# A change to a kernel

A Trainium2 kernel in raw Bass. Each change is traced through the code before it is run; then its result is given, and at the end why.

## The inputs

From the reference program:

~~~python
D_MODEL = 2048
BATCH = 1
SEQ = 256
DEPTH = 1
MOBA_HEADS = 8
MOBA_HEAD_DIM = 128
MOBA_WIDTH = MOBA_HEADS * MOBA_HEAD_DIM
MOBA_BLOCK = 256
MOBA_TOPK = 3
MOBA_Q_CHUNK = 64
PARTIAL_ROPE_DIM = MOBA_HEAD_DIM // 4
MLA_HEADS = 8
MLA_NOPE_DIM = 128
MLA_ROPE_DIM = 64
MLA_V_DIM = 128
MLA_Q_RANK = 512
MLA_KV_RANK = 256
MLA_WIDTH = MLA_HEADS * MLA_V_DIM
MLA_Q_BLOCK = 128
ROPE_THETA = 500000.0
D_FF = -(-8 * D_MODEL // (3 * 256)) * 256
EPS = 1e-6
N_BRANCHES = 2
IN_SIZES = (MOBA_WIDTH, MOBA_WIDTH, MOBA_WIDTH, MLA_Q_RANK, MLA_KV_RANK, MLA_ROPE_DIM, N_BRANCHES * D_MODEL)
IN_COLS = sum(IN_SIZES)
GLA_HEADS = 4
GLA_DK = 128
GLA_DV = 256
GLA_RANK = 16
GLA_TAU = 16.0
GLA_CHUNK = 64
DIFF_HEADS = 4
DIFF_DQK = 128
DIFF_DV = 2 * DIFF_DQK
Q_BLOCK = 128
D_FF_2 = 5632
CONV_W = 3
GLA_QK = GLA_HEADS * GLA_DK
GLA_V = GLA_HEADS * GLA_DV
DIFF_QK = DIFF_HEADS * 2 * DIFF_DQK
DIFF_V = DIFF_HEADS * DIFF_DV
MIX_WIDTH = GLA_V + DIFF_V
IN_COLS_2 = sum(IN_SPLITS)
def setup_inputs(seed=0):
    out = dict(first_inputs(seed))
    for name, value in second_inputs(seed + 1).items():
        if name != "x":
            out[name + "_2"] = value
    return out
def setup_inputs(seed=0):
    import zlib
    import numpy as np
    out = dict(_drawn_inputs(seed))
    spreads = {}
    factors = {'attn_norm': 5.311,
     'q_norm': 8.0,
     'kv_norm': 8.0,
     'b_alpha_2': 2.754,
     'lambda_q1_2': 8.0,
     'conv_b_2': 4.983,
     'ffn_norm': 8.0}
    for name, (base, spread) in spreads.items():
        noise = np.random.default_rng([zlib.crc32(name.encode()), seed]).standard_normal(out[name].shape)
        drawn = base * np.exp(spread * noise) if base else spread * noise
        out[name] = __import__('jax').numpy.asarray(drawn.astype(out[name].dtype))
    for name, factor in factors.items():
        out[name] = (out[name] * factor).astype(out[name].dtype)
    return out
~~~

## The kernel

This version passes the check below. Parts that the changes do not touch are left out, as marked.

~~~python
from contextlib import ExitStack
import numpy as np
import concourse.bass as bass
from concourse import mybir
F32 = mybir.dt.float32
F32R = mybir.dt.float32r
I32 = mybir.dt.int32
U16 = mybir.dt.uint16
ALU = mybir.AluOpType
ACT = mybir.ActivationFunctionType
AX = mybir.AxisListType
ds = bass.ds
P = 128
TT = 2
T = P * TT
W = 512
CK = 2
# ... lines 18 to 22 left out
D = 2048
KD = D // P
DT = D // W
# ... lines 26 to 30 left out
MH, MD = 8, 128
NOPE, ROPE, QR, KVR = 128, 64, 512, 256
MROPE = 32
QKV = 3 * MH * MD
C_CQ = QKV
C_CKV = C_CQ + QR
W_CKV = KVR + ROPE
C_GATE = C_CKV + W_CKV
UQ = MH * (NOPE + ROPE)
UKV = MH * (NOPE + MD)
THETA = 500000.0
GH, GK, GV, GR = 4, 128, 256, 16
# ... lines 43 to 48 stand in the diff
O2_ROWS = (8, 0, 12, 4)
PERIOD = 7
MOBA_FIRST, MLA_FIRST = 4, 4
GLA_FIRST, GLA_PERIOD = 6, 9
DIFF_FIRST = 48
# ... lines 54 to 56 left out
A0, E0, H0, B0, R0, M0 = 0, 8192, 22528, 26624, 34816, 47104
# ... lines 58 to 61 left out
S_K = dict(out=(0, 3, 5), ffn=(0, 2, 4), ffn2=(0, 3, 5))
S_AT = dict(out=(3, 1, 2), ffn=(0, 1, 2), ffn2=(0, 1, 2))
# ... lines 64 to 69 left out
F_FIRST = 1
# ... lines 71 to 85 left out
        at, start = 0, len(slots)
# ... lines 87 to 95 left out
class Count:
    def __init__(self, start, i=0, per=0):
        self.start, self.i, self.per = start, i, per
    def at(self, k):
        if self.per == 0 or (isinstance(self.i, int) and self.i == 0):
            return self.start + k
        return self.i * self.per + (self.start + k)
    def low(self, k):
        return self.start + k + (self.per * self.i if isinstance(self.i, int) else self.per)
class Chain:
    def __init__(self, eng, sem):
        self.eng, self.sem, self.base, self.k = eng, sem, 0, 0
# ... lines 108 to 126 left out
    yield 0
    if n > 1:
        with eng.Fori(1, n) as i:
            yield i
# ... lines 131 to 136 stand in the diff
    return w.rearrange("l (k p) n -> p (l k) n", p=P)
def two_blocks(nc, a, out):
    ctx = ExitStack()
    with ctx:
# ... lines 141 to 143 left out
        def sem(name):
            return ctx.enter_context(nc.semaphore(name))
        def at(name, word, shape, dt=F32):
            return nc.alloc_sbuf_tensor_at(name, [P] + shape, dt, offset=base + 4 * word)
        xa = [at("xa_hi", A0, [KD, T], F32R), at("xa_lo", A0 + 4096, [KD, T], F32R)]
        xb = [at("xb_hi", B0, [KD, T], F32R), at("xb_lo", B0 + 4096, [KD, T], F32R)]
        ff = [at("ff_hi", A0, [KF, T], F32R), at("ff_lo", A0 + KF * T, [KF, T], F32R)]
        ff_raw = at("ff_raw", A0, [KF, T])
        ff_lo = at("ff_in_place_lo", A0, [KF, T], F32R)
        ff_hi = at("ff_top_hi", A0 + KF * T, [KF, T], F32R)
        f0 = A0 + KF * T
        xf = at("xf", f0, [3, 2, 4, P], F32R)
        xf_raw = at("xf_raw", f0, [3, 2, 4, P])
        xo = at("xo", M0 + 2048, [1, 2, 4, P], F32R)
        xo_raw = at("xo_raw", M0 + 2048, [1, 2, 4, P])
# ... lines 159 to 162 left out
        td = at("td", B0, [2, 3, W], F32R)
        td_raw = at("td_raw", B0, [2, 3, W])
        ef = at("ef", B0 + 3072, [len(D_S), 2, 3, P], F32R)
        ef_raw = at("ef_raw", B0 + 3072, [len(D_S), 2, 3, P])
        ef4 = at("ef4", B0 + 3072, [len(D_S2), 2, 4, P], F32R)
        ef4_raw = at("ef4_raw", B0 + 3072, [len(D_S2), 2, 4, P])
        wf = at("wf", R0, [6, 2, CK, W], F32R)
        wf_raw = at("wf_raw", R0, [6, 2, CK, W])
        xin = at("xin", H0, [TT, D])
        hres = at("hres", H0, [TT, D])
        ct = [at("ct_hi", H0 + 1024, [6, T], F32R), at("ct_lo", H0 + 1024 + 6 * T, [6, T], F32R)]
        gates = at("gates", E0, [TT, 2 * D])
        qkv = at("qkv", E0 + 8192, [TT, QKV])
        qm = at("qm", E0 + 8192, [TT, UQ])
        kvm = at("kvm", E0 + 8192 + TT * UQ, [TT, UKV])
        proj2 = at("proj2", E0, [TT, IN2])
        g2bc = at("g2bc", E0 + 6144, [D])
        mres = at("mres", E0, [TT, D])
        frow = at("frow", B0, [TT, 2, W])
        tail_junk = at("tail_junk", B0 + 2048, [2, W])
        gfbc = at("gfbc", A0, [D])
        gf2bc = at("gf2bc", B0 + 3072, [D])
        sqx2 = at("sqx2", A0 + 2048, [TT, D])
# ... lines 186 to 190 left out
        m = M0
        stg = at("stg", m, [TT, W]); m += 1024
        planes = at("planes", m, [2, TT, W], U16)
        stg2 = at("stg2", m, [TT, W]); m += 1024
        dsum_d = at("dsum_d", m, [TT, W])
        tplanes = at("tplanes", m, [2, 4, T], U16)
# ... lines 197 to 205 left out
        cs = at("cs", m, [TT, 2, ROPE // 2]); m += 128
        causal = at("causal", m, [384]); m += 384
        kr = at("kr", m, [TT, ROPE]); m += 128
# ... lines 209 to 211 left out
        ang = at("ang", E0 + 512, [TT, 32])
        trn = at("trn", E0 + 640, [2, TT, 32])
        rnd = at("rnd", E0 + 768, [2, TT, 32])
        invf = at("invf", E0 + 896, [32])
        posi = at("posi", E0 + 960, [TT], I32)
# ... lines 217 to 222 stand in the diff
        krz = at("krz", E0 + 3072, [TT, 2, P])
        qrt = at("qrt", H0 + 2560, [MH // 2, T])
        krt = at("krt", H0 + 3584, [2, T])
        rope_t = [at(f"rope_t{j}", B0 + 2048 + 512 * j, [512]) for j in range(4)]
        dbias = at("dbias", E0 + TT * IN2, [384])
        lamr = at("lamr", E0 + TT * IN2 + 384, [4, P])
# ... lines 229 to 234 stand in the diff
        g_z = at("g_z", A0 + 512, [T])
        g_e = at("g_e", A0 + 768, [T])
        g_b = at("g_b", A0 + 1024, [T])
        g_at = at("g_at", A0 + 1280, [3, P])
        g_chunk = at("g_chunk", A0 + 1664, [T])
        walpha = at("walpha", A0 + 1920, [GH * GK])
        gat = at("gat", A0 + 2816, [T])
        g_x = at("g_x", A0 + 4096, [LEVELS, T])
        g_m = at("g_m", A0 + 6144, [LEVELS, P])
        o_strips = [proj2[:, :, c:c + W] for c in (C2["dv"], C2["gv"], C2["dv"] + W, C2["gv"] + W)]
        sig = proj2[:, :, 0:GH * GV]
# ... lines 246 to 271 left out
        turned = sem("turned")
# ... lines 273 to 302 left out
        var_ok = sem("var_ok")
        root_ok = sem("root_ok")
        rstd_ok = sem("rstd_ok")
        ang_ok = sem("ang_ok")
# ... lines 307 to 312 stand in the diff
        head_exp = sem("head_exp")
        head_probs = sem("head_probs")
        probs_turned = sem("probs_turned")
        probs_in = sem("probs_in")
# ... lines 317 to 357 left out
        w_in, w_in2 = rows_of(a["w_in"]), rows_of(a["w_in_2"])
# ... lines 359 to 362 left out
        PH = {}
# ... lines 364 to 384 left out
        for run, stages_of in enumerate((("out", "ffn", "down"), ("ffn2", "down2"))):
            tile0 = PH[stages_of[0]][1]
            for stage in stages_of:
                first = F_FIRST if stage == "ffn2" else 0
# ... lines 389 to 440 left out
        def halves_of(words):
            pairs_of = words.bitcast(U16).rearrange("p a (w h) -> p a w h", h=2)
            return [pairs_of[:, :, :, h] for h in range(2)]
# ... lines 444 to 450 left out
        def _(sp):
            def x_half(h):
                t, j = X_HALVES[h]
                sp.dma_start(xin[:, t, j * W:(j + 1) * W], a["x"][0][t * P:(t + 1) * P, j * W:(j + 1) * W])\
                    .then_inc(x_in[h], 16)
            def load(n, c, src):
                slot = (n.start + c) % RING
                if n.low(c) >= RING:
                    sp.wait_ge(lo_ready, n.at(c - RING + 1))
                w = src.shape[2]
                sp.dma_start(raw[:, slot, :, 0:w], src).then_inc(raw_in[slot], 16)
            def tile(n, c0, w, col, k, width=W):
                for c in range(k // CK):
                    load(n, c0 + c, w[:, CK * c:CK * c + CK, ds(col, width)])
            def plain(phase, w, col, k, n_pairs):
                n0 = PH[phase][0]
                per = 2 * k // CK
                for i in pairs(sp, n_pairs):
                    n = Count(n0, i, per)
                    if phase == "in2a":
                        for c in range(RING, k // CK):
                            load(n, c, w[:, CK * c:CK * c + CK, ds(col, W)])
                    elif phase == "qkv" and isinstance(i, int):
                        for c in range(k // CK):
                            for h in ((0,), (1,), (2, 3), (), (4, 5), (6, 7), (), ())[c]:
                                x_half(h)
                            if c == 0:
                                sp.dma_start(raw[:, n0 % RING, 0:1, :], w[:, 0:1, ds(col, W)]).then_inc(c0_in, 16)
                                sp.dma_start(raw[:, n0 % RING, 1:2, :], w[:, 1:2, ds(col, W)])\
                                    .then_inc(raw_in[n0 % RING], 16)
                                continue
                            load(n, c, w[:, CK * c:CK * c + CK, ds(col, W)])
                    else:
                        tile(n, 0, w, col + i * (2 * W), k)
                    tile(n, k // CK, w, (col + W) + i * (2 * W), k)
            def couple(phase, w1, w2, col1, col2, k, n_pairs):
                n0 = PH[phase][0]
                per = 2 * k // CK
                for i in pairs(sp, n_pairs):
# ... lines 490 to 504 stand in the diff
                if m:
                    sp.wait_ge(ff_out, m)
                sp.dma_start(tplanes[:, h, :, t * P:(t + 1) * P], planes[:, h, t, :], transpose=True)\
                    .then_inc(planes_turned, 16)
# ... lines 509 to 518 left out
            def pair_chunks(p):
                for k in range(p.nk):
                    for h in range(2):
                        c = p.chunk(k, h)
                        slot = f_slot[c]
                        if f_prev[c] is not None:
                            sp.wait_ge(f_used, f_prev[c] + 1)
                        else:
                            sp.wait_ge(lo_ready if slot < 2 else chunk_used, old_use(p, c))
                        w, col = {"out": (w_out, (2 * p.i + h) * W), "ffn": ((w_gate, w_up)[h], p.i * W), "down": (w_down, (2 * p.i + h) * W),
                                  "ffn2": (w_f2, h * DFF + p.i * W), "down2": (w_fo2, (2 * p.i + h) * W)}[p.stage]
                        sp.dma_start(wf_raw[:, slot, 1, :, :], w[:, CK * k:CK * k + CK, col:col + W])\
# ... lines 531 to 534 left out
            for c in range(RING):
                slot = (PH["in2a"][0] + c) % RING
                sp.wait_ge(f_used, last_in(slot // 2))
                sp.dma_start(raw[:, slot, :, :], w_in2[:, CK * c:CK * c + CK, 0:W]).then_inc(raw_in[slot], 16)
            plain("in2a", w_in2, 0, KD, 1)
            slot = PH["ga"][0] % RING
# ... lines 541 to 547 stand in the diff
                    col = j * W + i * (2 * W)
                    for c in range(KD // CK):
                        row = O2_ROWS[c // 2] + c % 2 * CK
                        load(n, j * KD // CK + c, w_o2[:, row:row + CK, ds(col, W)])
            couple("ffn2", w_f2, w_f2, 0, DFF, KD, F_FIRST)
# ... lines 553 to 555 left out
            for t in range(TT):
                for j in range(DT):
                    sp.wait_ge(fin_ok, DT * t + j + 1)
                    sp.dma_start(out[0, t * P:(t + 1) * P, j * W:(j + 1) * W],
                                 finals[j][:, t, :]).then_inc(out_done, 16)
            sp.wait_ge(out_done, 16 * DT * TT)
        @block.tensor
        def _(pe):
            def turn(item, src, pair, blocks=4, wait=True):
                if wait:
                    pe.wait_ge(staged, stages(item))
                for kb in range(blocks):
                    for t in range(TT):
                        last = nc.tensor.transpose(mis[pair][:, kb, t * P:(t + 1) * P],
                                                   src[:, t, kb * P:(kb + 1) * P], ident[:, :])
                last.then_inc(turned, 1)
            def tile(n, c0, k, x, tile_no, par, width=W, k0=0, sides=None, hook=None, beside=None):
                for c in range(k // CK):
                    if hook and c in hook:
                        hook[c]()
                    if beside is not None:
                        beside(c)
                    if c == 0 and tile_no.low(0) >= 2:
                        pe.wait_ge(acc_free[par], tile_no.at(0))
                    if sides is not None and c % 2 == 0:
                        pe.wait_ge(side, sides + c // 2 + 1)
                    slot = (n.start + c0 + c) % RING
                    pe.wait_ge(lo_ready, n.at(c0 + c + 1))
                    for kk in range(CK):
                        kb = c * CK + kk
                        for t in range(TT):
                            xh = x[0][:, k0 + kb, t * P:(t + 1) * P]
                            xl = x[1][:, k0 + kb, t * P:(t + 1) * P]
                            o = acc[par][:, t, 0:width]
                            wh, wl = hi[:, slot, kk, 0:width], lo[:, slot, kk, 0:width]
                            nc.tensor.matmul(o, xh, wh, start=kb == 0, stop=False)
                            nc.tensor.matmul(o, xh, wl, start=False, stop=False)
                            last = nc.tensor.matmul(o, xl, wh, start=False, stop=kb == k - 1)
                    last.then_inc(chunk_used, 1)
            def by_token(n, c0, k, x, tile_no, par, first, halves=None, side_of=None, hook=None, half_done=None):
# ... lines 596 to 622 left out
                for c in range(first):
                    chunk(c, (0, 1), True)
                for c in range(first, first + RING):
# ... lines 626 to 628 left out
                for c in range(first, first + RING):
                    chunk(c, (1,), True)
                for c in range(first + RING, last_c + 1):
# ... lines 632 to 634 left out
            def plain(phase, k, x, n_pairs, sides=None, item=None):
                n0, t0, _, per = PH[phase]
                with pe.Fori(0, n_pairs) as i:
                    n = Count(n0, i, 2 * per)
                    for j in range(2):
                        hook = None
                        if item is not None:
                            hook = {4: lambda j=j: turn(i * 2 + (item + j), stg, 0)}
                        tile(n, j * per, k, x, tiles_of(t0 + j, i, 2), (t0 + j) % 2,
                             sides=sides if j == 0 else None, hook=hook)
            def couple(phase, k, xs, n_pairs, hooks, sides=None, k0=(0, 0)):
                n0, t0, _, per = PH[phase]
                with pe.Fori(0, n_pairs) as i:
                    n = Count(n0, i, 2 * per)
                    for j in range(2):
                        tile(n, j * per, k, xs, tiles_of(t0 + j, i, 2), (t0 + j) % 2, k0=k0[j],
                             sides=sides if j == 0 else None,
# ... lines 652 to 658 stand in the diff
                        for x, src in enumerate((q, k)):
                            for t in range(TT):
                                last = nc.tensor.transpose(misf[s][:, x * T + t * P:x * T + (t + 1) * P],
                                                           src(n, s, t), ident[:, :])
                        last.then_inc(head_turned, 1)
                n = due(g, first, PERIOD, 2, GH)
                if n is not None:
                    if n:
                        pe.wait_ge(probs_in, head0 + 2 * n)
                    for s in range(2):
                        pe.wait_ge(head_qk, head0 + 2 * n + s + 1)
                        for t in range(TT):
                            o = misf[s][:, W + t * P:W + t * P + (t + 1) * P]
                            last = nc.tensor.matmul(o, b["qk"][s][:, 0, t * P:(t + 1) * P],
                                                    b["qk"][s][:, 1, 0:(t + 1) * P], start=True, stop=not rope)
# ... lines 674 to 676 left out
                        last.then_inc(head_scores, 1)
                n = due(g, first, PERIOD, PERIOD + 2, GH)
                if n is not None:
                    if values_in:
                        values_in(n)
                    for s in range(1 if diff else 2):
                        pe.wait_ge(probs_in, head0 + 2 * n + (2 if diff else s + 1))
                        if diff:
# ... lines 685 to 695 left out
                n = due(g, first, PERIOD, 6, GH)
                if n is not None:
                    for s in range(1 if diff else 2):
                        pe.wait_ge(head_probs, head0 + 2 * n + (2 if diff else s + 1))
# ... lines 700 to 702 left out
                        last.then_inc(probs_turned, 2 if diff else 1)
            def moba_steps(g):
                if g == MOBA_FIRST:
                    pe.wait_ge(roped, 1)
                attention_steps(g, MOBA_FIRST, 0, ab,
                                lambda n, s, t: qkv[:, t, (2 * n + s) * MD:(2 * n + s + 1) * MD],
                                lambda n, s, t: qkv[:, t, (MH + 2 * n + s) * MD:(MH + 2 * n + s + 1) * MD],
# ... lines 710 to 822 left out
            for i in pairs(pe, DT):
                n = Count(n0, i, 2 * per)
                if isinstance(i, int):
                    pe.wait_ge(y_done, MH)
                    tile(n, 0, 8, xb, tiles_of(t0), t0 % 2, beside=lambda c: mla_steps(4 * KD // CK + c))
                    pe.wait_ge(y_done, 2 * MH)
# ... lines 829 to 839 left out
            def touch(p, name, begun):
# ... lines 841 to 843 left out
                first = p is runs[p.run][0]
# ... lines 845 to 1027 left out
            def diff_steps(g):
                n = due(g, DIFF_FIRST, PERIOD, 0, GH)
                if n is not None:
                    if n == 0:
                        pe.wait_ge(gl_out, GH)
# ... lines 1033 to 1039 left out
            for j in range(NB):
                def beside(c, j=j):
                    gla_steps(j * per + c)
                    diff_steps(j * per + c)
                    if j == NB - 1 and c == 3:
                        pe.wait_ge(head_max, 2 * MH + 2 * GH)
# ... lines 1046 to 1072 left out
            def turn_half(m, pair):
                pe.wait_ge(staged, stages(i6 + m) - 1 + pair)
                src, done = ((stg, a_turned), (stg2, b_turned))[pair]
# ... lines 1076 to 1079 left out
                last.then_inc(done, 1)
# ... lines 1081 to 1122 left out
        def _(act):
# ... lines 1124 to 1136 left out
            def side_hi(item, dst, kb, gain=None, pair=0, blocks=4):
                act.wait_ge(turned, turns(item))
# ... lines 1139 to 1149 left out
            def ev(dst, par, scale, width=W):
                nc.scalar.activation(dst, acc[par][:, 0, 0:width], ACT.Copy, scale=scale)\
                    .then_inc(acc_free[par], 1)
            def square(src, dst, total):
                return nc.scalar.activation(dst, src, ACT.Square, accum_out=total)
            def half_hi(h, halves, dst, turned_ok, hi_ok, row):
                t, j = halves[h]
                act.wait_ge(turned_ok, h + 1)
                for q in range(4):
                    last = nc.scalar.activation(dst[0][:, 4 * j + q, t * P:(t + 1) * P],
                                                half_bank(h)[:, q * P:(q + 1) * P], ACT.Copy,
# ... lines 1161 to 1165 left out
            nc.scalar.activation(rs_tmp[:, 0:1], ident[:, 0:1], ACT.Copy)
            n0, t0, _, per = PH["qkv"]
            def x0_hi_block(q):
                return nc.scalar.activation(xa[0][:, q, 0:P], x0_place(q), ACT.Copy,
                                            scale=vec[:, V_ATT + q:V_ATT + q + 1])
            act.wait_ge(c0_in, 16)
            nc.scalar.activation(hi[:, n0 % RING, 0, :], raw[:, n0 % RING, 0, :], ACT.Copy).then_inc(c0_hi, 1)
# ... lines 1173 to 1177 left out
            nc.scalar.activation(hi[:, n0 % RING, 1, :], raw[:, n0 % RING, 1, :], ACT.Copy).then_inc(hi_ready, 1)
            x0_hi_block(2)
            x0_hi_block(3).then_inc(x_hi_ok, 1)
            for i in pairs(act, 3):
                n = Count(n0, i, 2 * per)
                for j in range(2):
                    for c in range(per):
# ... lines 1185 to 1197 left out
                            last.then_inc(cs_ok, 1)
                        if c == LEAD and (j == 1 or not isinstance(i, int)):
                            results(n, j * per - 1)
                            ev(qkv[:, 0, ds(i * (2 * W) + (j - 1) * W, W)], (t0 + j - 1) % 2, rs_x[:, 0:1])
# ... lines 1202 to 1216 stand in the diff
                        act.wait_ge(head_max, head0 + 2 * n + s + 1)
                        p = b["p"][s]
                        nc.scalar.activation(p[:, 0:P], p[:, 0:P], ACT.Exp, bias=mx[s][:, 0:1],
                                             accum_out=sm[s][:, 0:1])
                        nc.scalar.activation(p[:, P:], p[:, P:], ACT.Exp, bias=mx[s][:, 1:2],
                                             accum_out=sm[s][:, 1:2]).then_inc(head_exp, 1)
                n = due(g, first, PERIOD, 8, GH)
                if n is not None:
                    for s in range(1 if diff else 2):
                        act.wait_ge(probs_turned, head0 + 2 * n + (2 if diff else s + 1))
                        if n:
                            act.wait_ge(head_y, head0 + 2 * n + (0 if diff else s - 1))
                        nc.scalar.activation(b["pt"][s][:, :], misf[s][:, W:W + 384], ACT.Copy)\
                            .then_inc(probs_in, 2 if diff else 1)
                n = due(g, first, PERIOD, 11, GH)
                if n is not None:
                    for s in range(1 if diff else 2):
                        act.wait_ge(head_y, head0 + 2 * n + (2 if diff else s + 1))
                        out(n, s)
            def head_out(n, s, head0=MH):
                nc.scalar.activation(xb[0][:, head0 + 2 * n + s, :], misf[s][:, 0:T], ACT.Copy).then_inc(y_hi, 1)
            def moba_out(n, s):
                head_out(n, s, 0)
            def sigmoid(par, col):
                for t in range(TT):
                    nc.scalar.activation(gates[:, t, col:col + W], acc[par][:, t, :], ACT.Sigmoid,
                                         scale=rs_x[:, t:t + 1]).then_inc(acc_free[par], 1)
            n0, t0, _, per = PH["gate0"]
            n = Count(n0)
            for c in range(5 * per):
                if c == LEAD:
                    results(n, -1)
                    ev(qkv[:, 0, 5 * W:], (t0 - 1) % 2, rs_x[:, 0:1])
# ... lines 1250 to 1256 stand in the diff
            for c in range(per):
                if c == LEAD:
                    results(n, -1)
                    ev(stg[:, 0, :], t0 % 2, rs_x[:, 0:1])
# ... lines 1261 to 1266 left out
            for c in range(6):
                if c == LEAD:
# ... lines 1269 to 1273 left out
                    nc.scalar.activation(kr[:, :, :], stg[:, :, KVR:W_CKV], ACT.Copy).then_inc(squares, 1)
# ... lines 1275 to 1279 left out
                    ev(qm[:, 0, 0:W], tu % 2, rs_c[:, 0:1])
# ... lines 1281 to 1285 left out
            ev(qm[:, 0, W:2 * W], (tu + 1) % 2, rs_c[:, 0:1])
            split(n, 1)
            results(n, -1)
            ev(qm[:, 0, 2 * W:3 * W], (tu + 2) % 2, rs_c[:, 0:1])
            for j in range(2):
# ... lines 1291 to 1296 stand in the diff
                if c < 2 or c == MLA_FIRST:
                    split(n, c)
                if c < 2:
                    results(Count(PH["ukv"][0]), c + 2)
                    ev(kvm[:, 0, (c + 2) * W:(c + 3) * W], (tk + c) % 2, rs_c[:, 2:3])
                if c > per and c % per == LEAD:
                    results(n, c - LEAD - 1)
                    sigmoid((t0 + c // per - 1) % 2, D + (c // per - 1) * W)
                if c == MLA_FIRST:
# ... lines 1306 to 1312 stand in the diff
            for i in pairs(act, DT):
                n = Count(n0, i, 2 * per)
                first = isinstance(i, int)
                for c in range(2 * per):
                    if first and c == LEAD:
# ... lines 1318 to 1324 stand in the diff
            i1, i2 = PH["out"][2], PH["ffn"][2]
            def x_form_hi(stage, q):
                act.wait_ge(xf_sum, forms_due(stage, q))
                x, raw_x = x_place(stage, q)
                nc.scalar.activation(x[:, 0, :, :], raw_x[:, 1, :, :], ACT.Copy).then_inc(xf_hi, 1)
# ... lines 1330 to 1337 left out
            def f_hi_of(p, k, h):
# ... lines 1339 to 1344 left out
                nc.scalar.activation(wf[:, f_slot[c], 0, :, :], wf_raw[:, f_slot[c], 1, :, :], ACT.Copy)\
                    .then_inc(f_hi, 1)
            def t_hi_of(p, k):
                tt, tr = t_set(p, k)
                act.wait_ge(t4_ok, p.set(k) + 1)
                nc.scalar.activation(tt[:, 0, :, :], tr[:, 1, :, :], ACT.Copy).then_inc(t_hi, 1)
# ... lines 1351 to 1356 left out
            def plane_copy(m, h):
# ... lines 1358 to 1360 left out
                nc.scalar.activation(planes[:, h, :, :], halves_of(stg[:, :, :])[h], ACT.Copy).then_inc(planes_ok, 1)
            def ff_copy(m):
                act.wait_ge(planes_turned, 64 * (m + 1))
                for h in range(2):
                    last = nc.scalar.activation(halves_of(ff_raw[:, 4 * m:4 * m + 4, :])[h], tplanes[:, h, :, :],
                                                ACT.Copy)
                last.then_inc(ff_out, 1)
            def ff_split_hi(m, run=0):
                act.wait_ge(ff_out, FT * run + m + 1)
                act.wait_ge(ef_sum, len(D_S) * run + sum(k // 2 <= m for k in D_RUNS[run]))
                nc.scalar.activation(ff_hi[:, 4 * m:4 * m + 4, :], ff_raw[:, 4 * m:4 * m + 4, :], ACT.Copy)\
                    .then_inc(hi_side, 1)
                for q, k in enumerate(D_RUNS[run]):
                    if k // 2 == m:
                        dst, src = (ef4, ef4_raw) if run else (ef, ef_raw)
                        nc.scalar.activation(dst[:, q, 0, :, :], src[:, q, 1, :, :], ACT.Copy).then_inc(ef_hi, 1)
            def p1_copy(p):
# ... lines 1378 to 1390 left out
                nc.scalar.activation(sums_of(p)[0][:, 0, :], misf[0][:, 0:W], ACT.Copy).then_inc(p1_out, 1)
# ... lines 1392 to 1518 left out
            for c in range(2 * per):
# ... lines 1520 to 1536 left out
                if c == per + 4:
# ... lines 1538 to 1540 left out
                    ev(proj2[:, 0, 0:W], t0 % 2, rs_in2[:, 0:1])
# ... lines 1542 to 1545 left out
            nc.scalar.activation(hi_ga[:, n1 % RING, :, 0:GR], raw_ga[:, n1 % RING, :, 0:GR], ACT.Copy)\
                .then_inc(hi_ready, 1)
            n0, t0, i4, per = PH["in2b"]
            def gla_steps(g):
                h = due(g, GLA_FIRST, GLA_PERIOD, 14, GH)
# ... lines 1551 to 1555 left out
                h = due(g, GLA_FIRST, GLA_PERIOD, 2, GH)
                if h is not None:
# ... lines 1558 to 1560 left out
                    nc.scalar.activation(g_qk[:, :, :].rearrange("p a b -> p (a b)"), misf[0][:, 0:W], ACT.Copy)\
                        .then_inc(gl_qk, 1)
                h = due(g, GLA_FIRST, GLA_PERIOD, 3, GH)
# ... lines 1564 to 1568 left out
                for half in range(2):
                    h = due(g, GLA_FIRST, GLA_PERIOD, 5 + half, GH)
                    if h is not None:
                        act.wait_ge(gl_dec, 2 * h + half + 1)
# ... lines 1573 to 1578 stand in the diff
                last.then_inc(y_hi, 2)
            def silu(par, col):
                for t in range(TT):
                    nc.scalar.activation(sig[:, t, col:col + W], acc[par][:, t, :], ACT.Silu,
                                         scale=rs_in2[:, t:t + 1]).then_inc(acc_free[par], 1)
            for j in range(NB):
                for c in range(per):
                    if c == LEAD:
                        results(Count(n0), j * per - 1)
                        if j == 0:
                            ev(proj2[:, 0, W:2 * W], (t0 - 1) % 2, rs_in2[:, 0:1])
                            act.wait_ge(scales_turned, 1)
                            nc.scalar.activation(gat[0:GR, :], misf[1][0:GR, W:W + T], ACT.Copy).then_inc(scales_in, 1)
                        elif BESIDE[j - 1] == C2["gg"]:
                            silu((t0 + j - 1) % 2, 0)
                        else:
                            ev(proj2[:, 0, BESIDE[j - 1]:BESIDE[j - 1] + W], (t0 + j - 1) % 2, rs_in2[:, 0:1])
                    if j == 4 and c == 0:
                        act.wait_ge(lam_sum, 1)
                        nc.scalar.activation(lam2, lam2, ACT.Exp).then_inc(lam_exp, 1)
                    g = j * per + c
                    early = any(due(g, GLA_FIRST, GLA_PERIOD, step, GH) is not None for step in (3, 5, 6))
# ... lines 1601 to 1607 stand in the diff
                        root(6, rs_o[:, 8:12])
                    if g == 77:
                        side_hi(i4, xa, 0, gains(V_DIF, 2) * 2, 1)
# ... lines 1611 to 1617 stand in the diff
                    root(7, rs_o[:, 12:16])
                if c == 3:
                    results(Count(PH["o2"][0]), -1)
                    silu((PH["o2"][1] - 1) % 2, W)
# ... lines 1622 to 1762 left out
            def strip_squares2(j):
                src = (stg, stg2)[j]
# ... lines 1765 to 1796 left out
        def _(dve):
            chain = Chain(dve, dve_chain)
            V = nc.vector
            def split(n, c, width=W):
                slot = (n.start + c) % RING
                dve.wait_ge(hi_ready, n.at(c + 1))
                V.tensor_tensor(lo[:, slot, :, 0:width], raw[:, slot, :, 0:width],
                                hi[:, slot, :, 0:width].bitcast(F32), ALU.subtract).then_inc(lo_ready, 1)
# ... lines 1805 to 1829 left out
            def ev(dst, par, scale, width=W):
                V.tensor_scalar(dst, acc[par][:, 1, 0:width], scale, None, ALU.mult).then_inc(acc_free[par], 1)
# ... lines 1832 to 1919 left out
            def attention_steps(g, first, head0, b, scale, bias, out, diff):
                n = due(g, first, PERIOD, 11, GH)
                if n is not None:
                    for s in range(1 if diff else 2):
                        dve.wait_ge(y_hi, head0 + 2 * n + (2 if diff else s + 1))
                        out(n, s)
                n = due(g, first, PERIOD, 4, GH)
                if n is not None:
                    for s in range(2):
                        dve.wait_ge(head_scores, head0 + 2 * n + s + 1)
                        if n:
                            dve.wait_ge(probs_turned, head0 + 2 * n + (0 if diff else s - 1))
                        p = b["p"][s]
                        chain.step(V.scalar_tensor_tensor(p[:, :], misf[s][:, W:W + 384], scale, bias[:, :],
                                                          ALU.mult, ALU.add))
                        V.tensor_reduce(mx[s][:, 0:1], p[:, 0:P], AX.X, ALU.max, negate=True)
                        V.tensor_reduce(mx[s][:, 1:2], p[:, P:384], AX.X, ALU.max, negate=True).then_inc(head_max, 1)
                    if diff:
                        chain.step(V.tensor_scalar(bias[:, :], bias[:, :], 0.25, None, ALU.mult))
                n = due(g, first, PERIOD, 6, GH)
                if n is None:
                    return
                for s in range(2):
                    dve.wait_ge(head_exp, head0 + 2 * n + s + 1)
                    p = b["p"][s]
                    chain.step(V.reciprocal(rc[s][:, :], sm[s][:, :]))
                    if diff and s == 1:
                        chain.step(V.tensor_scalar(rc[s][:, :], rc[s][:, :], lam[:, 0:1], -1.0, ALU.mult, ALU.mult))
                        dve.wait_ge(head_probs, head0 + 2 * n + 1)
                        p0 = b["p"][0]
                        V.scalar_tensor_tensor(p0[:, 0:P], p[:, 0:P], rc[1][:, 0:1], p0[:, 0:P], ALU.mult, ALU.add)
                        V.scalar_tensor_tensor(p0[:, P:384], p[:, P:384], rc[1][:, 1:2], p0[:, P:384],
                                               ALU.mult, ALU.add).then_inc(head_probs, 1)
                    else:
                        chain.mark(V.tensor_scalar(p[:, 0:P], p[:, 0:P], rc[s][:, 0:1], None, ALU.mult))
                        V.tensor_scalar(p[:, P:384], p[:, P:384], rc[s][:, 1:2], None, ALU.mult)\
                            .then_inc(head_probs, 1)
            def moba_out(n, s):
# ... lines 1958 to 2011 left out
            def head_out(n, s, head0=MH):
# ... lines 2013 to 2041 left out
            for i in pairs(dve, DT):
                n = Count(n0, i, 2 * per)
                first = isinstance(i, int)
# ... lines 2045 to 2176 left out
            def ff_split_lo(m, run=0):
# ... lines 2178 to 2180 left out
                for q, k in enumerate(D_RUNS[run]):
                    if k // 2 == m:
                        dve.wait_ge(ef_hi, len(D_S) * run + q + 1)
                        dst, src = (ef4, ef4_raw) if run else (ef, ef_raw)
# ... lines 2185 to 2284 left out
            for done in (p1_out, v_ok, x_ok, y_ok):
                V.engine_nop().then_inc(done, 1)
# ... lines 2287 to 2340 left out
            for c in range(2 * per):
# ... lines 2342 to 2363 left out
                if c == per + 4:
                    dve.wait_ge(squares, SQ["x2"])
                    V.tensor_scalar(rs_x2, ss_x2, 1.0 / D, EPS, ALU.mult, ALU.add).then_inc(var_ok, 1)
# ... lines 2367 to 2448 left out
            def diff_out(n, s):
# ... lines 2450 to 2465 left out
            for j in range(NB):
                for c in range(per):
# ... lines 2468 to 2488 left out
                    if g == 64:
                        dve.wait_ge(gl_sq, GH)
# ... lines 2491 to 2495 left out
                    if g == 76:
                        dve.wait_ge(acc_free[(t0 + NB - 2) % 2], 2 * ((t0 + NB - 2) // 2 + 1))
# ... lines 2498 to 2523 left out
            def last_gained(t, dst, tile_no, gain, k, ss4, ss, rs, squared):
# ... lines 2525 to 2527 left out
                V.tensor_scalar(rs[:, t:t + 1], ss[:, t:t + 1], 1.0 / D, EPS, ALU.mult, ALU.add).then_inc(var_ok, 1)
# ... lines 2529 to 2683 left out
            def strip_gained(j):
                src = (stg, stg2)[j]
# ... lines 2686 to 2740 left out
            def variance(t):
                dve.wait_ge(squares, SQ["g0"] + t)
                chain.step(V.tensor_reduce(ss_g[:, t:t + 1], ss_g4[:, 4 * t:4 * t + 4 + t], AX.X, ALU.add))
                V.tensor_scalar(rs_g[:, t:t + 1], ss_g[:, t:t + 1], 1.0 / D, EPS, ALU.mult, ALU.add).then_inc(var_ok, 1)
# ... lines 2745 to 2770 left out
        def _(pool):
# ... lines 2772 to 2824 left out
            pool.wait_ge(y_done, 2 * MH)
# ... lines 2826 to 2852 left out
            pool.wait_ge(turned, turns(PH["in2b"][2] + 3))
# ... lines 2854 to 2873 left out
~~~

## The check

Each version is built for the chip and then run in the instruction-level simulator with its race detector on. The run must end, and the outputs must be finite and agree with the reference within bounds. A version can fail by a data race, a semaphore race, a deadlock, NaN or inf, wrong values, a read of memory that it has not written, or a refusal by the build. The simulator fills memory that was never written with NaN and refuses most reads of bytes that still belong to an earlier tile.

## Change 1, to the kernel above

~~~diff
--- before.py
+++ after.py
@@ -43,6 +43,7 @@
 LEVELS = 8
 C2 = dict(gq=0, gk=512, gv=1024, gg=2048, ga=3072, dq=3088, dk=4112, dv=5136)
 IN2 = 6160
+HEAD_DMA = {0: (1, 2, 3), MH: (1, 2, 3), 2 * MH: (1, 3)}
 BESIDE = [C2["gv"], C2["gv"] + W, C2["dq"], C2["dk"], C2["dv"], C2["dq"] + W, C2["dk"] + W, C2["dv"] + W,
           C2["gg"], C2["gg"] + W]
 NB = len(BESIDE)
@@ -131,6 +132,8 @@
 def due(g, first, period, step, n):
     turn, rest = divmod(g - first - step, period)
     return turn if rest == 0 and 0 <= turn < n else None
+def turned_before(head0, n, by_dma):
+    return sum((m in HEAD_DMA[h]) == by_dma for h in HEAD_DMA for m in range(GH) if (h, m) < (head0, n))
 def landed(n, c):
     return Count(16 * ((n.start + c) // RING + 1), n.i, 16 * n.per // RING).at(0)
 def rows_of(w):
@@ -217,6 +220,9 @@
         posf = at("posf", E0 + 968, [TT])
         junk = at("junk", E0 + 1024, [TT, D])
         ab = dict(qk=[at(f"ab_qk{s}", M0 + 1024 + 512 * s, [2, T]) for s in range(2)],
+                  both=at("ab_both", M0 + 1024, [4, T]),
+                  planes=at("ab_planes", H0, [2, TT, W], U16),
+                  turned=at("ab_turned", H0 + 1024, [2, 4, T], U16),
                   p=[at(f"ab_p{s}", M0 + 2048 + 384 * s, [384]) for s in range(2)],
                   pt=[at(f"ab_pt{s}", M0 + 3072 + 384 * s, [384]) for s in range(2)])
         qr = at("qr", E0 + 2048, [TT, MH * ROPE])
@@ -229,6 +235,9 @@
         lamj = at("lamj", E0 + TT * IN2 + 896, [2, P])
         sq = at("sq", E0 + TT * IN2 + 1152, [TT, GV])
         db = dict(qk=[at(f"db_qk{s}", A0 + 3072 + 512 * s, [2, T]) for s in range(2)],
+                  both=at("db_both", A0 + 3072, [4, T]),
+                  planes=at("db_planes", A0 + 4096, [2, TT, W], U16),
+                  turned=at("db_turned", A0 + 5120, [2, 4, T], U16),
                   p=[at(f"db_p{s}", A0 + 7168 + 384 * s, [384]) for s in range(2)],
                   pt=[at("db_pt", A0 + 2432, [384])])
         g_qk = at("g_qk", A0, [2, T])
@@ -307,6 +316,7 @@
         cs_ok = sem("cs_ok")
         roped = sem("roped")
         head_turned = sem("head_turned")
+        head_planes, head_planes_turned = sem("head_planes"), sem("head_planes_turned")
         head_qk = sem("head_qk")
         head_scores = sem("head_scores")
         head_max = sem("head_max")
@@ -490,15 +500,30 @@
                     n = Count(n0, i, per)
                     tile(n, 0, w1, col1 + i * W, k)
                     tile(n, k // CK, w2, col2 + i * W, k)
+            def turn_heads(g, first, head0, b):
+                for n in HEAD_DMA[head0]:
+                    i = g - (first + PERIOD * n - 1)
+                    if 0 <= i < 4:
+                        h, t = divmod(i, 2)
+                        sp.wait_ge(head_planes, 2 * turned_before(head0, n, True) + h + 1)
+                        sp.dma_start(b["turned"][:, h, :, t * P:(t + 1) * P], b["planes"][:, h, t, :], transpose=True)\
+                            .then_inc(head_planes_turned, 16)
             plain("qkv", w_in, 0, KD, 3)
-            plain("gate0", w_in, C_GATE, KD, 2)
+            for j in range(4):
+                for c in range(KD // CK):
+                    load(Count(PH["gate0"][0]), j * KD // CK + c, w_in[:, CK * c:CK * c + CK, ds(C_GATE + j * W, W)])
+                    turn_heads(j * KD // CK + c, MOBA_FIRST, 0, ab)
             tile(Count(PH["cq"][0]), 0, w_in, C_CQ, KD)
             tile(Count(PH["ckv"][0]), 0, w_in, C_CKV, KD, W_CKV)
             for j in range(3):
                 tile(Count(PH["uq"][0]), 2 * j, w_uq, j * W, 4)
             for j in range(4):
                 tile(Count(PH["ukv"][0]), j, w_ukv, j * W, 2)
-            plain("gate1", w_in, C_GATE + D, KD, 2)
+            for j in range(4):
+                for c in range(KD // CK):
+                    load(Count(PH["gate1"][0]), j * KD // CK + c,
+                         w_in[:, CK * c:CK * c + CK, ds(C_GATE + D + j * W, W)])
+                    turn_heads(j * KD // CK + c, MLA_FIRST, MH, ab)
             couple("branch", w_a, w_b, 0, 0, 8, DT)
             def turn_plane(m, h, t):
                 sp.wait_ge(planes_ok, 2 * m + h + 1)
@@ -541,7 +566,9 @@
             sp.wait_ge(lo_ready, PH["ga"][0] - RING + 1)
             sp.dma_start(raw_ga[:, slot, :, 0:GR], w_in2[:, :, C2["ga"]:C2["ga"] + GR]).then_inc(raw_in[slot], 16)
             for j, col in enumerate(BESIDE):
-                tile(Count(PH["in2b"][0]), j * PH["in2b"][3], w_in2, col, KD)
+                for c in range(KD // CK):
+                    load(Count(PH["in2b"][0]), j * PH["in2b"][3] + c, w_in2[:, CK * c:CK * c + CK, ds(col, W)])
+                    turn_heads(j * PH["in2b"][3] + c, DIFF_FIRST, 2 * MH, db)
             for i in pairs(sp, DT // 2):
                 n = Count(PH["o2"][0], i, 2 * KD // CK)
                 for j in range(2):
@@ -652,7 +679,7 @@
                              hook={4: lambda: hooks(i)} if hooks and j == 0 else None)
             def attention_steps(g, first, head0, b, q, k, v, rope, diff, values_in=None):
                 n = due(g, first, PERIOD, 0, GH)
-                if n is not None:
+                if n is not None and n not in HEAD_DMA[head0]:
                     if head0 + 2 * (n - 1) > 0 and n != 1:
                         pe.wait_ge(y_done, head0 + 2 * max(n - 1, 0))
                     for s in range(2):
@@ -1202,15 +1229,34 @@
                         if isinstance(i, int) and j == 0 and c == 0:
                             continue
                         split(n, j * per + c)
-            def attention_steps(g, first, head0, b, out, diff):
+            def heads(src, col, pitch, width):
+                return src[:, :, col:col + 2 * pitch].rearrange("p t (s f) -> p t s f", s=2)[:, :, :, 0:width]
+            def attention_steps(g, first, head0, b, q, k, out, diff):
                 n = due(g, first, PERIOD, 2, GH)
-                if n is not None:
+                if n in HEAD_DMA[head0]:
+                    act.wait_ge(head_planes_turned, 64 * turned_before(head0, n + 1, True))
+                    act.wait_ge(head_scores, head0 + 2 * n)
+                    for h in range(2):
+                        last = nc.scalar.activation(halves_of(b["both"][:, :, :])[h], b["turned"][:, h, :, :], ACT.Copy)
+                    last.then_inc(head_qk, 2)
+                elif n is not None:
                     for s in range(2):
-                        act.wait_ge(head_turned, head0 + 2 * n + s + 1)
+                        act.wait_ge(head_turned, 2 * turned_before(head0, n, False) + s + 1)
                         if n:
                             act.wait_ge(head_scores, head0 + 2 * n + s - 1)
                         nc.scalar.activation(b["qk"][s][:, :, :].rearrange("p a b -> p (a b)"),
                                              misf[s][:, 0:W], ACT.Copy).then_inc(head_qk, 1)
+                n = due(g, first, PERIOD, -5, GH)
+                if n in HEAD_DMA[head0]:
+                    done = turned_before(head0, n, True)
+                    if done:
+                        act.wait_ge(head_planes_turned, 64 * done)
+                    for h in range(2):
+                        to = b["planes"][:, h, :, :].rearrange("p t (s x w) -> p t s x w", s=2, x=2)
+                        for x, src in enumerate((q, k)):
+                            words = src(n).bitcast(U16).rearrange("p t s (w h) -> p t s w h", h=2)
+                            last = nc.scalar.activation(to[:, :, :, x, :], words[:, :, :, :, h], ACT.Copy)
+                        last.then_inc(head_planes, 1)
                 n = due(g, first, PERIOD, 5, GH)
                 if n is not None:
                     for s in range(2):
@@ -1250,7 +1296,9 @@
                 if c > per and c % per == LEAD:
                     results(n, c - LEAD - 1)
                     sigmoid((t0 + c // per - 1) % 2, (c // per - 1) * W)
-                attention_steps(c, MOBA_FIRST, 0, ab, moba_out, False)
+                attention_steps(c, MOBA_FIRST, 0, ab, lambda n: heads(qkv, 2 * n * MD, MD, MD),
+                                lambda n: heads(qkv, (MH + 2 * n) * MD, MD, MD),
+                                moba_out, False)
                 split(n, c)
             n0, t0, i0, per = PH["cq"]
             n = Count(PH["ckv"][0])
@@ -1291,6 +1339,10 @@
                 split(n, j + 2)
                 results(n, j)
                 ev(kvm[:, 0, j * W:(j + 1) * W], (tk + j) % 2, rs_c[:, 2:3])
+            def mla_q(n):
+                return heads(qm, 2 * n * (NOPE + ROPE), NOPE + ROPE, NOPE)
+            def mla_k(n):
+                return heads(kvm, 2 * n * (NOPE + MD), NOPE + MD, NOPE)
             n0, t0, _, per = PH["gate1"]
             n = Count(n0)
             for c in range(4 * per):
@@ -1306,7 +1358,7 @@
                     act.wait_ge(krt_turned, 1)
                     nc.scalar.activation(qrt[:, :, :], mis[0][:, :, :], ACT.Copy)
                     nc.scalar.activation(krt[:, :, :], mis[1][:, 0:2, :], ACT.Copy).then_inc(krt_in, 1)
-                attention_steps(c, MLA_FIRST, MH, ab, head_out, False)
+                attention_steps(c, MLA_FIRST, MH, ab, mla_q, mla_k, head_out, False)
                 if c >= 2 and c != MLA_FIRST:
                     split(n, c)
             n0, t0, i0, per = PH["branch"]
@@ -1318,7 +1370,7 @@
                         results(n, -1)
                         sigmoid((t0 - 1) % 2, 7 * W)
                     if first:
-                        attention_steps(4 * KD // CK + c, MLA_FIRST, MH, ab, head_out, False)
+                        attention_steps(4 * KD // CK + c, MLA_FIRST, MH, ab, mla_q, mla_k, head_out, False)
                     if not first and c == 7:
                         side_hi(i + (i0 - 1), xa, i * 4 - 4)
                     split(n, c)
@@ -1573,6 +1625,10 @@
                         gx = g_x[:, 4 * half:4 * half + 4, :].rearrange("p a b -> p (a b)")
                         chain.step(nc.scalar.activation(gx, gx, ACT.Abs))
                         nc.scalar.activation(gx, gx, ACT.Exp, scale=-1.0 / 16.0).then_inc(gl_exp, 1)
+            def diff_q(n):
+                return heads(proj2, C2["dq"] + 2 * n * GK, GK, GK)
+            def diff_k(n):
+                return heads(proj2, C2["dk"] + 2 * n * GK, GK, GK)
             def diff_out(n, s):
                 for t in range(TT):
                     last = square(misf[0][:, t * GV:(t + 1) * GV], sq[:, t, :], ss_o[:, 8 + 2 * n + t:9 + 2 * n + t])
@@ -1601,7 +1657,7 @@
                     if early:
                         split(Count(n0), g)
                     gla_steps(g)
-                    attention_steps(g, DIFF_FIRST, 2 * MH, db, diff_out, True)
+                    attention_steps(g, DIFF_FIRST, 2 * MH, db, diff_q, diff_k, diff_out, True)
                     if g == 64:
                         root(5, rs_o[:, 0:8])
                     if g == 69:
@@ -1611,7 +1667,7 @@
                     if not early:
                         split(Count(n0), g)
             def last_heads(c):
-                attention_steps(NB * KD // CK + c, DIFF_FIRST, 2 * MH, db, diff_out, True)
+                attention_steps(NB * KD // CK + c, DIFF_FIRST, 2 * MH, db, diff_q, diff_k, diff_out, True)
                 split(Count(PH["o2"][0]), c)
                 if c == 1:
                     side_hi(i4 + 1, xa, 4, gains(V_GLA, 2) * 2, 1)
~~~

### Trace

1. Hunks in order.
- `HEAD_DMA` gives the n that go by DMA: 1,2,3 for MOBA, 1,2,3 for MLA, 1,3 for DIFF. `turned_before` counts earlier n of either kind.
- `ab` gains `both` (M0+1024), `planes` (H0) and `turned` (H0+1024). `db` gains them at A0+3072, A0+4096 and A0+5120.
- Semaphores `head_planes` and `head_planes_turned` are added.
- SP: gate0, gate1 and in2b loads are unrolled, with `turn_heads` after each load.
- PE: step 0 transposes are skipped for DMA n, and their `y_done` wait goes too.
- ACT: step 2 copies `turned` into `both`; step -5 writes `planes`. The callers pass q and k.

2. Sizes. `planes` is 2·2·512·2 = 4096 bytes, 1024 words: H0..H0+1024. `turned` is 2·4·256·2 = 4096 bytes: H0+1024..H0+2048. `both` is 1024 words, M0+1024..M0+2048, exactly `ab_qk0` then `ab_qk1`. In `db`, `both` is A0+3072..4096, `planes` ..5120, `turned` ..6144. None grows the total.

3. Layout. `(s x w)` with s=2, x=2, w=128 fills W=512, so block a = 2s+x. The DMA sends [128,512] to `turned[:, h, :, t*P:...]`, so `both[2s+x]` is `qk[s][x]`, with tokens along the row. That matches what `misf[s][x*T+t*P]` gave. The low and high U16 halves are both carried; ACT computes in fp32, and a 16-bit integer is exact there. The DMA transpose is 2-byte, issued from SP, into SBUF, 128 partitions, with 32-byte aligned destinations: legal by the Trainium skill's DMA page. The ACT operands are p,t,s,w, partitions in dim 0. Column ends: MLA q n=3 is 1152+384=1536=UQ; k is 1536+512=2048=UKV; DIFF k n=3 ends at dk+1024=dv. In bounds.

4. Semaphore arithmetic. `head_turned`: MOBA n=0 waits 1,2; MLA n=0: `turned_before(8,0,False)`=1, so 3,4; DIFF n=0: 5,6; DIFF n=2: 7,8. PE increments exactly two per non-DMA n. `head_planes`: MOBA n=1 waits 1,2; n=3 5,6; MLA n=1 7,8; DIFF n=1 13,14; n=3 15,16. ACT gives two per DMA n. `head_planes_turned`: four DMAs of 16 are 64 per n; step 2 waits 64 for MOBA n=1, 448 for DIFF n=1, 512 for n=3. `head_qk` rises by 2, so PE's waits head0+2n+1 and +2 are both met.

5. Could two generations share the DMA count? The next n's DMAs wait on `head_planes`, which ACT raises at step -5, the same g as step 2 of the n before. The step 2 block, with its full-count wait, stands first in the function. Only four DMAs are ever uncounted, so every wait asks for the full sum of issued ones.

6. Can `turned` be overwritten while ACT reads it? MOBA n=2: planes at g=13, after the n=1 copy at g=13; the DMA waits that later ACT instruction, and ACT is strict FIFO. `planes` n=2 is written after `wait_ge(head_planes_turned, 64)`. Closed.

7. Deadlock on SP? `raw`, `hi` and `lo` in 12288 words suggest RING=4, although its line is left out. Load 10 waits lo of chunk 6, and ACT splits 6 after the planes at c=6, so the first DMA at g=10 finds its count. Load 13 needs chunk 9; the fourth DMA follows it; ACT waits for it at c=13, before split 13. No cycle. MLA has the same numbers. DIFF n=1: planes g=50, DMAs 54..57, copy 57; n=3: 64, 68..71, 71, all below 80. Last MOBA DMA is g=27 below 32.

8. ACT now reads `qkv` directly; is rope ordered? At g=6 ACT first does n=0: `act.wait_ge(head_turned, ...)`, and PE raised that after `pe.wait_ge(roped, 1)` at g=4, the only rope wait for all heads. The step -5 block comes after it. Ordered.

9. MLA n=1 at g=6 reads `kvm[:, 1]`, written by DVE. PE by g=4 has passed gate1's first `acc_free` wait, which needs both evacuators of the tile two before, and DVE evacuates in order; ACT gets this through `head_turned`. n=3 is read at g=20, long after the c<2 evacuations and later such waits. DIFF n=3 at g=64 reads the dk+W tile; at g=64 n=2's `head_turned` is waited first, and PE read that very tile. The exact PE wait is in left-out lines.

10. The removed `y_done` wait. It once stood between y(n-1) being read from `misf[s][:, 0:T]` and values(n) overwriting it. Is that open now? PE at step 6 of n waits `head_probs`, raised by DVE at first+7n+6. DVE's `out(n-1)` is at first+7n+4, earlier on the FIFO, and itself waits `y_hi` from ACT. So values(n) at step 9 comes after both reads. The DIFF n=2 transposes keep `y_done` ≥ 18.

11. `qk` overwrite: the DMA branch waits `head_scores` ≥ head0+2n, both heads of n-1. Good for both halves.

12. Region sharing. `ab_turned` lies in `ct_hi` (H0+1024..2560). MOBA's last copy is g=27, before cq. MLA DMAs start at g=10, behind ACT's planes at c=6, after `results(ukv, 3)` at c=1, so PE has finished reading ct. `qrt` starts at H0+2560. `ab_planes` lies on `xin[:, 0, 0:1024]`; x is consumed ahead of the rope chain, and Pool's later stage waits `y_done` 2·MH. Whether a hidden buffer stands at H0 cannot be seen.

13. `db_planes` and `db_turned` lie on `g_x`. ACT writes at g=50 after `head_turned` 5,6, which PE raises after `gl_out` ≥ GH. `xa` is filled there from g=77, after the copy at 71, behind `side_hi` on ACT. Closed.

14. The unrolled loads keep columns and counts: tile j at column jW, chunk 8j+c. Two more semaphores are added; the total is not printed.

15. Nothing fails in the printed lines. The riskiest new accesses are the direct ACT read of `qkv`, closed by `head_turned` after `roped`, and values(n) without `y_done`, closed by `head_probs`. Remaining doubt is an unseen user of H0 or of the counters. The forecast is a pass.

Verdict before the run: it passes the check (chance of passing: 82 in 100).

### Result

The version read memory that it had not written, or went out of bounds.

~~~text
RuntimeError: Attempt to read data for sbuf tensor ab_qk0_122 (id: 79) accessed memory that's potentially conflicting with
  - ab_both_124 (line 150, 
~~~

## Trying a fix

The refused read is of `ab_qk0_122`, id 79; the bytes conflict with `ab_both_124`. Line 150 belongs to the latter and counts to the allocation in `at`; the message is cut after it. Both start at M0+1024. Head pair n=0 is written through `b["qk"][s]`, but for MOBA n=1 the new ACT branch writes `b["both"]`, while PE's score matmuls still read `b["qk"][s]`. Values and addresses agree (512 words per s), yet the bytes now belong to the other tensor. Step 2 checked only the addresses. The copy must write through the tensors that PE reads. Blocks 2s and 2s+1 of `turned` are q and k of head s, so four copies do it, without touching PE. `db["both"]` has the same slip; the shared branch mends it, and both aliases go.

~~~diff
--- before.py
+++ after.py
@@ -221,5 +221,4 @@
         junk = at("junk", E0 + 1024, [TT, D])
         ab = dict(qk=[at(f"ab_qk{s}", M0 + 1024 + 512 * s, [2, T]) for s in range(2)],
-                  both=at("ab_both", M0 + 1024, [4, T]),
                   planes=at("ab_planes", H0, [2, TT, W], U16),
                   turned=at("ab_turned", H0 + 1024, [2, 4, T], U16),
@@ -236,5 +235,4 @@
         sq = at("sq", E0 + TT * IN2 + 1152, [TT, GV])
         db = dict(qk=[at(f"db_qk{s}", A0 + 3072 + 512 * s, [2, T]) for s in range(2)],
-                  both=at("db_both", A0 + 3072, [4, T]),
                   planes=at("db_planes", A0 + 4096, [2, TT, W], U16),
                   turned=at("db_turned", A0 + 5120, [2, 4, T], U16),
@@ -1238,5 +1236,7 @@
                     act.wait_ge(head_scores, head0 + 2 * n)
                     for h in range(2):
-                        last = nc.scalar.activation(halves_of(b["both"][:, :, :])[h], b["turned"][:, h, :, :], ACT.Copy)
+                        for s in range(2):
+                            last = nc.scalar.activation(halves_of(b["qk"][s][:, :, :])[h],
+                                                        b["turned"][:, h, 2 * s:2 * s + 2, :], ACT.Copy)
                     last.then_inc(head_qk, 2)
                 elif n is not None:
~~~

Every write and read of the scores' operands that these copies fill now goes through `qk[0]` or `qk[1]`, and the four copies cover the same 1024 words. The last copy still adds 2 to `head_qk`, after the same waits, so no count changes; no space is added. The planes and turned buffers are already written and read by their own names. What remains is a fault that the first one hid: an unseen user of H0, or an order around `misf` or `g_x`. Chance of passing: 80 in 100.

The patched version stopped with an error in the simulator.

~~~text
RuntimeError: an output partially overlaps an input of the same instruction, and the engine reads and writes as it goes rather than reading the whole input first, so it would read bytes it has already written. Use disjoint tensors, an exact alias, or a layout whose writes trail its reads.
~~~

### A second try, on top of the first

The conflict of names is gone: the first cause held, and a fault that it hid now shows. The new message names no tensor; the arithmetic does. `kvm` starts at E0+8192+TT*UQ = 19456 and holds TT*UKV = 4096 words, so it ends at 23552. `ab_planes` takes H0..H0+1024 = 22528..23552: exactly `kvm[:, 1, 1024:2048]`, token half 1 of heads 4 to 7. For MLA n=1 ACT overwrites them; for n=2 it reads head 4's keys there while writing planes, the likely refused instruction. `qkv` ends at 22528, so MOBA was clear. Step 12 missed `kvm`. The planes need 1024 words free until MLA's last planes DMA has landed, at g=27. B0+7168..B0+8192 is `xb[1]` blocks 12..15, which the printed code first writes for MLA n=2 at g=29.

~~~diff
--- before.py
+++ after.py
@@ -221,5 +221,5 @@
         junk = at("junk", E0 + 1024, [TT, D])
         ab = dict(qk=[at(f"ab_qk{s}", M0 + 1024 + 512 * s, [2, T]) for s in range(2)],
-                  planes=at("ab_planes", H0, [2, TT, W], U16),
+                  planes=at("ab_planes", B0 + 7168, [2, TT, W], U16),
                   turned=at("ab_turned", H0 + 1024, [2, 4, T], U16),
                   p=[at(f"ab_p{s}", M0 + 2048 + 384 * s, [384]) for s in range(2)],
~~~

The new place ends at R0 and lies clear of `rope_t`, which ends at B0+4096. ACT waits for the planes DMAs at g=27, before the `y_hi` that lets DVE write blocks 12 and 13 at g=29; blocks 14 and 15 follow later. `ab_turned` starts at 23552, where `kvm` ends, so it may stay. No count changes. The remaining risk is a left-out buffer in the upper part of `xb_lo`, or a fault in the DIFF heads, which may not have run yet. Chance of passing: 80 in 100.

The patched version passed the check.

The run confirms the two patches together; they were not run on a chip. The first patch only quiets the check: the same values reach the same bytes, now through the tensors that PE reads. The second moves the planes off live data. No wait is added and the DMA path is kept. "which the printed code first writes" overstates: the `xb[1]` write is in left-out lines; only ACT's `xb[0]` is printed. That the new place is free thus rests on left-out lines and on the run that passed. "an unseen user of H0" was the printed `kvm`. Neither the DIFF hunk nor the place for MOBA was tested alone.

## Why change 1 failed

Ownership goes with the tensor, not with the address: most reads of bytes written through one `at(...)` tensor are refused through another that lies over them. The rule comes from the check. Before the change, write and read both used `b["qk"][s]`. The old bytes, layout and `head_qk` order were already right there, so that read would not harm a chip (not run).

The second fault has its own rule: scratch may take only bytes that hold nothing still to be read. The run stopped because an instruction's output partially overlapped its input; that it was the MLA planes copy is likely, and moving the planes alone let the version pass. Before the change nothing was placed at H0 while MLA's heads still read the tail of `kvm`. This one is no matter of names: by the code, keys and values of later heads would be overwritten.

On a chip. Only the checker objects to the first fault, the read through the other tensor; by the code and the pages no harm to the result on a chip follows from it (not run).

The trace in hindsight. Step 2 held the first fault and passed over it: "`both` is 1024 words, M0+1024..M0+2048, exactly `ab_qk0` then `ab_qk1`". It took equal addresses as enough. Step 3 compared layouts only ("That matches what `misf[s][x*T+t*P]` gave"), and step 11 checked when `qk` may be overwritten, again without the name.

Step 12 held the second. It listed `ct_hi`, `qrt` and `xin` as sharers of the region and left the rest as "Whether a hidden buffer stands at H0 cannot be seen". The sharer was printed: `kvm` starts inside the E0 area and runs past H0. Step 9 even followed reads of `kvm[:, 1]` without asking where that half ends. Adding up start and size of each tensor placed below H0 would have shown it.

Step 15, "Nothing fails in the printed lines", is therefore false. The semaphore values of step 4 hold, and the patched version passed with them unchanged.

To carry over. When a change adds a second `at(...)` tensor over bytes that already have one, follow every write to its reader by tensor name as well as by address: in this check, a write through one tensor followed by a read through the other is in most cases refused even if bytes and order are right. For new scratch, also compute where each tensor placed before it ends; one that starts in another area may run into it.
